# A change to a kernel

A Trainium2 kernel in raw Bass for eight cores. Each change is traced through the code before it is run; then its result is given, and at the end why.

## The inputs

From the reference program:

~~~python
D_MODEL = 1024
BATCH = 1
SEQ = 512
DEPTH = 1
CHUNK = 64
D_MIX = D_MODEL
D_SSM = D_MIX // 2
SSM_GROUP = 16
N_SSM_GROUPS = D_SSM // SSM_GROUP
SSM_STATE = 64
D_CONV = D_MIX - D_SSM
CONV_WIDTH = 31
D_IN_PROJ = D_SSM + 2 * D_CONV
PEER_HEADS = 8
PEER_KEYS = 128
PEER_EXPERTS = PEER_KEYS * PEER_KEYS
PEER_TOPK = 16
PEER_DKEY = 256
PEER_HALF = PEER_DKEY // 2
PEER_BLOCK = 128
EPS = 1e-6
DT_MIN = 0.001
DT_MAX = 0.1
kernel_name = "hybrid_s5_conformer_peer_block"
~~~

The reference program's inputs, by name, type and shape, before any split over the cores:

~~~text
x: float32 [1, 512, 1024]
norm1_g: float32 [1, 1024]
w_in: float32 [1, 1024, 1536]
lam_re: float32 [1, 32, 64]
lam_im: float32 [1, 32, 64]
log_dt: float32 [1, 32]
ssm_b_re: float32 [1, 32, 64, 16]
ssm_b_im: float32 [1, 32, 64, 16]
ssm_c_re: float32 [1, 32, 16, 64]
ssm_c_im: float32 [1, 32, 16, 64]
ssm_d: float32 [1, 512]
glu_w: float32 [1, 32, 16, 16]
glu_b: float32 [1, 512]
conv_w: float32 [1, 31, 512]
conv_b: float32 [1, 512]
conv_ln_g: float32 [1, 512]
conv_ln_b: float32 [1, 512]
w_out: float32 [1, 1024, 1024]
norm2_g: float32 [1, 1024]
peer_wq: float32 [1, 1024, 2048]
peer_k1: float32 [1, 128, 128]
peer_k2: float32 [1, 128, 128]
peer_u: float32 [1, 16384, 1024]
peer_v: float32 [1, 16384, 1024]
final_g: float32 [1024]
~~~

## The kernel

This version passes the check below. Parts that the changes do not touch are left out, as marked.

~~~python
from contextlib import ExitStack
import numpy as np
import concourse.bass as bass
from concourse import mybir
F32 = mybir.dt.float32
F32R = mybir.dt.float32r
U32 = mybir.dt.uint32
ALU = mybir.AluOpType
ACT = mybir.ActivationFunctionType
AX_X = mybir.AxisListType.X
CORES = 8
P = 128
D = 1024
T = 512
OWN = T // CORES
NC = D // P
BANK = 512
GROUPS, CH, STATE = 32, 16, 64
PAIRS = GROUPS // 2
D_SSM = GROUPS * CH
SUB = P // CH
NSUB = T // SUB
OWN_SUB = OWN // SUB
# ... lines 24 to 27 left out
HALF_SUB = SUB // 2
D_CONV = D - D_SSM
CT = D_CONV // P
WIDTH = 31
XC = 96
C0 = XC - OWN - (WIDTH - 1)
HEADS, KEYS, TOPK = 8, 128, 16
HP = HEADS // 2
EXPERTS = KEYS * KEYS
EPS = 1e-6
NEG = -3.0e38
U_SLOTS, V_SLOTS = 10, 11
BATCH = 4
V_LAG = BATCH + 1
ROUTE_AFTER = 1
# ... lines 43 to 49 stand in the diff
V_D = V_CW + CT * WIDTH
NV = V_D + CT
S_LR, S_LI, S_DT, S_BR, S_BI = (PAIRS * i for i in (0, 1, 2, 3, 3 + CH))
NS = S_BI + PAIRS * CH
PW = 2 * CH
QUADS = P // PW
TWO_PI = (6.28125, 0.0019350051879882812, 3.019916050e-07)
# ... lines 57 to 64 left out
REG_C = 21600
DVE_PARTS = 4
# ... lines 67 to 73 left out
    def step(self, ins):
        ins.then_inc(self.sem, 1)
        self.n += 1
        self.eng.wait_ge(self.sem, self.n)
# ... lines 78 to 83 left out
def build(nc, vecs, ssm, wdiag_d, cblk_d, bt_d, xw_d, xc_d, xr_d, winu_d, winc_d, wout_d, wq_d, bd_d, keys_d, g2_d, gf_d, u_tab, v_tab,
          out_d):
    with ExitStack() as ctx:
        def sb(name, shape, dt=F32):
            return ctx.enter_context(nc.sbuf_tensor(name, shape, dt))
        def sem(name):
            return ctx.enter_context(nc.semaphore(name))
        def sems(text):
            return map(sem, text.split())
# ... lines 93 to 99 stand in the diff
        keyT = sb("keyT", [P, 2, KEYS])
        bd = sb("bd", [P, CT, P])
        xr = sb("xr", [P, D])
        xn = sb("xn", [P, D])
        hc = sb("hc", [P, CT, XC])
        cv = sb("cv", [P, CT, OWN])
        cv_sq = sb("cv_sq", [P, CT, OWN])
        ln_std = sb("ln_std", [P, OWN])
        rstd = sb("rstd", [P, T // P])
        rstd_c = sb("rstd_c", [P, 1])
        ss2 = sb("ss2", [P, 4])
        x2T = sb("x2T", [P, NC, OWN])
        q_sb = sb("q_sb", [P, 4 * P])
        qT = sb("qT", [P, 2, P])
        dots = sb("dots", [P, HP, TOPK])
        gact = sb("gact", [P, HP, TOPK])
        gates = sb("gates", [P, HP, TOPK])
        eid = sb("eid", [P, HP, TOPK], U32)
        gstat = sb("gstat", [P, HP, 4])
# ... lines 119 to 142 stand in the diff
        own_s = [reg_b[:, i * 1024:(i + 1) * 1024].rearrange("p (a t) -> p a t", a=PAIRS) for i in range(4)]
        u_blk = own_s[3].rearrange("p (a q) t -> p a q t", q=QUADS)
        rot_a, rot_b = reg_b[:, 6656:7168], reg_b[:, 7168:7680]
        decay = reg_b[:, 6656:7680].rearrange("p (a t) -> p a t", a=PAIRS)
        wout = reg_b.rearrange("p (k n) -> p k n", k=NC)
        g2b, gfb, junk = (reg_b[:, i * 1024:(i + 1) * 1024] for i in range(3))
        v_lhs = reg_b[:, 3072:4096].rearrange("p (s k t) -> p s k t", s=LHS_SLOTS, k=BATCH)
# ... lines 150 to 158 left out
        topi = sb("topi", [P, 2, TOPK], U32)
        seli = sb("seli", [P, TOPK], U32)
        pos_u = sb("pos_u", [P, 2, TOPK], U32)
        TAB = PAIRS * (SUB + 1)
        with nc.sbuf_tensor("parts_c", [P, REG_C], F32R) as parts_c:
            pass
        reg_c = sb("reg_c", [P, REG_C])
# ... lines 166 to 177 left out
        rev_r, rev_i = (cut(PAIRS * SUB).rearrange("p (a k) -> p a k", a=PAIRS) for _ in range(2))
        small = cut(14 * PAIRS).rearrange("p (i a) -> p i a", i=14)
        m1_flat = cut(2 * PAIRS * P)
        m1 = m1_flat.rearrange("p (r a m) -> p r a m", r=2, a=PAIRS)
        ab_flat = cut(2 * PAIRS * P)
        ab_r, ab_i = (ab_flat[:, i * PAIRS * P:(i + 1) * PAIRS * P].rearrange("p (a j h) -> p a j h", a=PAIRS, j=SUB)
# ... lines 184 to 196 left out
        wdiag = reg_a[:, 8192:8192 + WIDTH * P].rearrange("p (k m) -> p k m", k=WIDTH)
        cprod = [reg_a[:, o:o + OWN * WIDTH].rearrange("p (t k) -> p t k", t=OWN) for o in (12288, 6144, 0)]
        wq = [reg[:, o:o + 4096].rearrange("p (k n) -> p k n", k=NC)
              for reg, o in ((reg_c, 0), (reg_a, 12288), (reg_a, 4096), (reg_a, 8192))]
        wq0_lo, wq0_hi = (parts_c[:, o:o + 4096].rearrange("p (k n) -> p k n", k=NC) for o in (0, 4096))
        x2_parts = parts_c[:, 8192:8192 + NC * P].rearrange("p (k e t) -> p k e t", k=NC, e=2)
        wc_hi, wc_lo = (parts_c[:, o:o + 4096].rearrange("p (a n) -> p a n", a=CT) for o in (9216, 13312))
        yc_hi, yc_lo = (parts_c[:, o:o + CT * P].rearrange("p (a e t) -> p a e t", a=CT, e=2) for o in (17408, 17920))
        uring = reg_c[:, 0:U_SLOTS * 1024].rearrange("p (s n) -> p s n", s=U_SLOTS)
        vring = reg_c[:, U_SLOTS * 1024:(U_SLOTS + V_SLOTS) * 1024].rearrange("p (s n) -> p s n", s=V_SLOTS)
        PS = ctx.enter_context(nc.psum_tensor("PS", [P, 8, BANK], F32))
        vec_in, prm_in, xc_in, misc_in, gb_in = sems("vec_in prm_in xc_in misc_in gb_in")
# ... lines 209 to 223 stand in the diff
        rev_done, abr_done, abi_done, turn_done, far_done, pw_done, ceff_done = sems(
            "rev_done abr_done abi_done turn_done far_done pw_done ceff_done")
        u_done, u_out, nat_out, uto_done, uto_out, own_in_done, bu_done, v_read = sems(
            "u_done u_out nat_out uto_done uto_out own_in_done bu_done v_read")
        scan_done, own_done, m1_part, m1_out, ut_done, us_out, z_done, z_read, hom_done = sems(
            "scan_done own_done m1_part m1_out ut_done us_out z_done z_read hom_done")
        y_done, y_out, gate_done, gsig_done, ys_done = sems("y_done y_out gate_done gsig_done ys_done")
        xcs_done, xcsq_done, msc_done, stdc_done, rstdc_done, v_done, g_done, gs_done, h_done, ht_done, hc_done = sems(
            "xcs_done xcsq_done msc_done stdc_done rstdc_done v_done g_done gs_done h_done ht_done hc_done")
        own_used, cv_done, mean_done, cen_done, cvsq_done, var_done, lnstd_done, hn_done, yc_done = sems(
            "own_used cv_done mean_done cen_done cvsq_done var_done lnstd_done hn_done yc_done")
        wo_done, x2_done, ss2_done, std2_done, rstd2_done, x2t_done, x2t_out, xn_done = sems(
            "wo_done x2_done ss2_done std2_done rstd2_done x2t_done x2t_out xn_done")
        q_done, q_out, qt_done, qt_out, s_done, s_used, top_done, eid_done, negmax_done, exp_done = sems(
            "q_done q_out qt_done qt_out s_done s_used top_done eid_done negmax_done exp_done")
        dots_done, gelu_done, lhs_done, v_used, u_used, peer_done, fin_done, fss_done, fstd_done, y_ready = sems(
            "dots_done gelu_done lhs_done v_used u_used peer_done fin_done fss_done fstd_done y_ready")
        out_stored = sem("out_stored")
        cprod_done, cprod_act, fss_sum, fgain_done, fgain_pool, frstd_done, y_scaled = sems(
# ... lines 243 to 247 left out
        def taps_of(a):
            own = hc[:, a, C0:C0 + OWN]
            w = vec[:, V_CW + a * WIDTH:V_CW + (a + 1) * WIDTH].rearrange("p (o k) -> p o k", o=1)
            return (bass.AP(tensor=own.tensor, offset=own.offset, ap=[*own.ap, [1, WIDTH]]),
                    w.broadcast_to([P, OWN, WIDTH]))
        def outer(k, c0):
            n = k.shape[-1]
            return (k.rearrange("p a (k o) -> p a k o", o=1).broadcast_to([P, PAIRS, n, CH]),
                    prm[:, c0:c0 + PAIRS * CH].rearrange("p (a o h) -> p a o h", a=PAIRS, o=1).broadcast_to(
                        [P, PAIRS, n, CH]))
        def turn_on(tt, step, r, i, n, more, ta, tb):
            lo, hi = slice(1, more + 1), slice(n + 1, n + more + 1)
            wr, wi = (x[:, :, n:n + 1].broadcast_to([P, PAIRS, more]) for x in (r, i))
            ta, tb = (x.rearrange("p (a k) -> p a k", a=PAIRS) for x in (ta, tb))
            tt(r[:, :, hi], r[:, :, lo], wr, ALU.mult)
            tt(ta, i[:, :, lo], wi, ALU.mult)
            tt(i[:, :, hi], r[:, :, lo], wi, ALU.mult)
            step(tt(tb, i[:, :, lo], wr, ALU.mult))
            tt(r[:, :, hi], r[:, :, hi], ta, ALU.subtract)
            step(tt(i[:, :, hi], i[:, :, hi], tb, ALU.add))
        def turn_back(tt, step, half):
# ... lines 269 to 273 left out
            step(tt(re, re, im, ALU.subtract))
            tt(s_r, s_r, s, ALU.mult)
            step(tt(s_i, s_i, c, ALU.mult))
            return tt(s_r, s_r, s_i, ALU.add)
        @block.sync
        def _(sp):
            for k in range(NC):
                sp.dma_start(xw[:, k, :], xw_d[:, k, :]).then_inc(chunk_in[k], 16)
                if k == 0:
                    sp.dma_start(vec[:], vecs).then_inc(vec_in, 16)
                sp.dma_start(winu[:, k, :], winu_d[:, k, :]).then_inc(chunk_in[k] if k else w0_in, 16)
# ... lines 285 to 288 left out
            sp.dma_start(xc, xc_d).then_inc(xc_in, 16)
# ... lines 290 to 293 left out
            sp.wait_ge(u_done, 4)
# ... lines 295 to 316 left out
        def _(pool):
            pool.iota(tab["kk"], [[0, PAIRS], [1, SUB + 1]], base=0, channel_multiplier=0,
                      allow_small_or_imprecise_dtypes=True).then_inc(pool_chain, 1)
            for at, n, base, each in ((0, OWN, 1, 1), (OWN, RUN, 0, SUB), (OWN + RUN, RUNS, 0, SUB * RUN)):
                pool.iota(steps[:, at:at + n], [[each, n]], base=base, channel_multiplier=0,
                          allow_small_or_imprecise_dtypes=True).then_inc(pool_chain, 1)
            pool.memset(ident[:], 0.0).then_inc(pool_chain, 1)
# ... lines 324 to 329 stand in the diff
            pool.wait_ge(pool_chain, 6)
            pool.affine_select(out=ident[:], in_=ident[:], compare_op=ALU.not_equal, fill=1.0, base=0,
                               pattern=[[-1, P]], channel_multiplier=1).then_inc(const_ok, 1)
            pool.affine_select(out=pair_eye[:], in_=pair_eye[:], compare_op=ALU.not_equal, fill=1.0, base=0,
                               pattern=[[-1, OWN]], channel_multiplier=1).then_inc(pool_chain, 1)
            pool.wait_ge(pool_chain, 7)
            pool.affine_select(out=pair_eye[:], in_=pair_eye[:], compare_op=ALU.not_equal, fill=1.0, base=-OWN,
# ... lines 337 to 355 stand in the diff
                pool.memset(far[:, :, 0:1], one)
                ins = pool.tensor_copy(far[:, :, 1:2], turn[:, :, OWN:OWN + 1])
            step(ins)
            for n, more in ((1, 1), (2, 2), (4, RUNS - 1 - 4)):
                turn_on(tt, step, far_r, far_i, n, more, spare[:, 0:PAIRS * more], spare[:, 384:384 + PAIRS * more])
            pool.wait_ge(mag_done, 1)
# ... lines 362 to 367 left out
            for half in range(2):
                pool.wait_ge(scan_done, half + 1)
                turn_back(tt, step, half).then_inc(own_done, 1)
            pool.wait_ge(hc_done, 1)
            for a in (3, 2):
                tt(cprod[a - 1], *taps_of(a), ALU.mult).then_inc(cprod_done, 1)
# ... lines 374 to 384 stand in the diff
            for kind, n in order:
                hp, k = divmod(n, TOPK)
                if kind == "u":
                    if k % 8 == 0:
                        pool.wait_ge(eid_done, n // 8 + 1)
                    s = n_u % U_SLOTS
# ... lines 391 to 402 left out
            pool.wait_ge(fin_done, 1)
            pool.wait_ge(gb_in, 32)
            tt(junk[0:OWN, 0:BANK], xr[0:OWN, 0:BANK], gfb[0:OWN, 0:BANK], ALU.mult).then_inc(fgain_pool, 1)
        @block.scalar
        def _(act):
            act.wait_ge(warm_zero, 1)
# ... lines 409 to 422 stand in the diff
            act.activation(small[:, 0, :], prm[:, S_DT:S_DT + PAIRS], ACT.Exp).then_inc(dt_done, 1)
            for k in range(1, 3):
                window_chunk(k)
            act.wait_ge(angle_done, 1)
            act.activation(tab["mag"], tab["exps"], ACT.Exp).then_inc(trig_done, 1)
            act.activation(tab["sin"], tab["red"], ACT.Sin).then_inc(trig_done, 1)
            act.activation(tab["sinh"], tab["half"], ACT.Sin).then_inc(trig_done, 1)
            for k in range(3, NC):
                window_chunk(k)
            act.wait_ge(exps_done, 1)
            for a in range(PAIRS):
                ins = act.activation(mags[:, a, :], steps[:], ACT.Exp, scale=small[:, 1, a:a + 1])
# ... lines 435 to 452 stand in the diff
            for j2 in range(2):
                act.activation(
                    uT.rearrange("p a (c j i) -> p j a c i", c=OWN_SUB, j=2)[:, j2],
                    PS[:, 4 + 2 * j2, :].rearrange("p (i a c) -> p a c i", i=HALF_SUB, a=CT)[:, :, 32 - OWN_SUB:32],
                    ACT.Copy).then_inc(uto_out, 1)
            def decay_table(n):
                act.wait_ge(m1_part, nth_table(n))
                act.activation(m1[:, n // 4, (n % 4) * 4:(n % 4) * 4 + 4, :].rearrange("p a m -> p (a m)"),
                               PS[:, 6 + n % 2, :], ACT.Copy).then_inc(m1_out, 1)
            def sub_inputs(n):
                act.wait_ge(ut_done, n + 1)
                for e in range(2):
                    for j2 in range(2):
                        src = PS[e * 64:(e + 1) * 64, 6 + n % 2, :].rearrange("p (a j c) -> p a j c", a=4, j=2)
                        dst = u_sub[j2 * 64:(j2 + 1) * 64].rearrange("p (a e) c -> p a e c", e=2)
                        act.activation(dst[:, 4 * n:4 * n + 4, e, 0:PAST], src[:, :, j2, 0:PAST], ACT.Copy
# ... lines 469 to 473 left out
            act.activation(g_sig, PS[0:XC, 5, :], ACT.Sigmoid, scale=rstd_c[0:XC]).then_inc(gs_done, 1)
            act.wait_ge(ht_done, 1)
            act.activation(hc[:].rearrange("p a t -> p (a t)"), PS[:, 7, 0:CT * XC], ACT.Copy).then_inc(hc_done, 1)
            act.wait_ge(hc_done, 1)
            for k in range(WIDTH):
                ins = act.activation(cprod[0][:, :, k], hc[:, 1, C0 + k:C0 + k + OWN], ACT.Copy,
                                     scale=vec[:, V_CW + WIDTH + k:V_CW + WIDTH + k + 1])
# ... lines 481 to 484 left out
            for a in range(CT):
                act.activation(y_sig[:, a, :], PS[:, 3, a * OWN:(a + 1) * OWN], ACT.Sigmoid,
                               bias=vec[:, V_GB + a:V_GB + a + 1]).then_inc(gsig_done, 1)
            act.activation(warm[:], epsc[:], ACT.Sqrt)
            def wq_parts(lo, hi):
                for k in range(lo, hi):
                    act.wait_ge(wq0_in[k // CT], 16)
                    act.activation(wq0_hi[:, k], wq[0][:, k], ACT.Copy).then_inc(hi_done, 1)
            act.wait_ge(wout_in[1], 16)
            for n in range(2 * CT):
                h, a = divmod(n, CT)
                half = slice(h * BANK, (h + 1) * BANK)
                act.activation(wc_hi[:, a, half], wout[:, CT + a, half], ACT.Copy).then_inc(hi_done, 1)
# ... lines 498 to 502 left out
            act.activation(ln_std[:], PS[:, 7, OWN:2 * OWN], ACT.Sqrt, bias=epsc[:]).then_inc(lnstd_done, 1)
            act.wait_ge(hn_done, 1)
            for a in range(CT):
                act.activation(yc[:, a], cv[:, a, :], ACT.Silu, bias=vec[:, V_LB + a:V_LB + a + 1],
                               scale=vec[:, V_LG + a:V_LG + a + 1]).then_inc(yc_done, 1)
            act.activation(warm[:], epsc[:], ACT.Sqrt)
# ... lines 509 to 513 left out
            act.activation(ss2[:, 1:2], ss2[:, 0:1], ACT.Sqrt, bias=epsc[:], scale=1.0 / D).then_inc(std2_done, 1)
            act.wait_ge(rstd2_done, 1)
            def query(hp):
                act.wait_ge(q_done, hp + 1)
                rows = slice(0, P if hp == 0 else OWN)
                act.activation(q_sb[rows], PS[rows, hp % 2, :], ACT.Copy, scale=ss2[rows, 2:3]).then_inc(q_out, 1)
                act.wait_ge(qt_done, hp + 1)
                act.activation(qT[:].rearrange("p i n -> p (i n)"), PS[:, 2, 0:2 * P], ACT.Copy).then_inc(qt_out, 1)
            def exps(hp):
                act.wait_ge(negmax_done, hp + 1)
                act.activation(gates[:, hp, :], selv[:, hp, :], ACT.Exp, bias=gstat[:, hp, 0:1]).then_inc(exp_done, 1)
# ... lines 525 to 528 left out
            for b in range(BATCHES):
                hp, i = divmod(b, PER_HP)
                act.wait_ge(dots_done, b + 1)
                part = slice(i * BATCH, (i + 1) * BATCH)
                act.activation(gact[:, hp, part], dots[:, hp, part], ACT.Gelu).then_inc(gelu_done, 1)
                if i == ROUTE_AFTER and hp + 1 < HP:
                    exps(hp + 1)
            act.activation(warm[:], epsc[:], ACT.Sqrt)
# ... lines 537 to 543 left out
            act.activation(ss2[0:OWN, 1:2], ss2[0:OWN, 2:3], ACT.Sqrt, bias=ss2[0:OWN, 3:4], scale=1.0 / D
                           ).then_inc(fstd_done, 1)
            act.wait_ge(frstd_done, 1)
            act.wait_ge(fgain_done, 1)
            act.activation(junk[0:OWN, BANK:D], junk[0:OWN, BANK:D], ACT.Copy, scale=ss2[0:OWN, 2:3]
                           ).then_inc(y_scaled, 1)
            act.wait_ge(y_scaled, 1)
# ... lines 551 to 580 stand in the diff
                for j in range(HALF_SUB):
                    for a in range(CT):
                        for j2 in range(2):
                            rows = slice(j2 * 64 + 32, j2 * 64 + 64)
                            mm = pe.transpose(PS[:, 4 + 2 * j2, (j * CT + a) * 32:(j * CT + a + 1) * 32],
                                              u_nat[rows, j, a * P:(a + 1) * P], ident[rows, rows])
                mm.then_inc(uto_done, 1)
            def own_states():
                pe.wait_ge(u_out, 4)
# ... lines 590 to 597 left out
            def transposes(i):
# ... lines 599 to 606 left out
                for a in range(4):
                    if a == 0 and kind == "table":
                        pe.wait_ge((abr_done, abi_done)[n // 4], 1)
                    if kind == "table":
                        src = (ab_r, ab_i)[n // 4][:, (n % 4) * 4 + a].rearrange("p j h -> p (j h)")
                    else:
                        src = u_sb[:, 2 * (4 * n + a):2 * (4 * n + a) + 2].rearrange("p g j h -> p (g j h)")
                    mm = pe.transpose(bank[:, a * P:(a + 1) * P], src, ident[:])
                mm.then_inc(m1_part if kind == "table" else ut_done, 1)
            def conv_product(half, k):
                if k == 0:
                    pe.wait_ge(winc_in[1 - half], 16)
                mm = pe.matmul(PS[0:XC, 4 + half, :], xc[:, k, :], winc[:, 1 - half, k, :],
# ... lines 620 to 622 left out
            def sub_states(half):
                pe.wait_ge(us_out, 8 * (half + 1))
                pe.wait_ge(v_read, 2)
                for ri in range(2):
                    for g in range(half * GROUPS // 2, (half + 1) * GROUPS // 2):
# ... lines 628 to 631 left out
            pe.wait_ge(xcs_done, 1)
# ... lines 633 to 637 left out
            pe.wait_ge(std_done, 1)
# ... lines 639 to 674 left out
            for a in range(CT):
                mm = pe.transpose(PS[:, 7, a * XC:(a + 1) * XC], h_sb[:, a * P:(a + 1) * P], ident[0:XC, 0:XC])
# ... lines 677 to 687 left out
            def taps(lo, hi):
                for k in range(lo, hi):
# ... lines 690 to 723 left out
            def turn_x2(h):
                pe.wait_ge(x2_done, h + 1)
                for k in range(CT):
                    c = h * BANK + k * P
                    mm = pe.transpose(PS[:, 6 + h, k * OWN:(k + 1) * OWN], xr[0:OWN, c:c + P], ident[0:OWN, 0:OWN])
                mm.then_inc(x2t_done, 1)
# ... lines 730 to 736 stand in the diff
                    if h == 1 and a == 1:
                        turn_x2(0)
                mm.then_inc(wo_done, 1)
            def first_queries():
                for k in range(NC):
                    if k == TURN_AT:
                        turn_x2(1)
                    if k % CT == 0:
                        pe.wait_ge(x2t_out, k // CT + 1)
# ... lines 746 to 752 stand in the diff
                mm.then_inc(q_done, 1)
            def queries(hp):
                if hp == 0:
                    first_queries()
                    return
                pe.wait_ge(wq_in[hp], 16)
# ... lines 759 to 800 left out
        def _(dve):
            ch = Chain(dve, dve_chain)
            step = ch.step
            tt, ts, stt = dve.tensor_tensor, dve.tensor_scalar, dve.scalar_tensor_tensor
            dt, lrdt, lidt, den, fr, fi, t1, t2, nr, t3, t4, zero, nfr, nfi = (small[:, i, :] for i in range(14))
            lr, li = prm[:, S_LR:S_LR + PAIRS], prm[:, S_LI:S_LI + PAIRS]
# ... lines 807 to 819 stand in the diff
            tt(lrdt, lr, dt, ALU.mult)
            step(tt(lidt, li, dt, ALU.mult))
            dve.sem_inc(exps_done, 1)
            tt(tab["exps"], per_k(lrdt), tab["kk"], ALU.mult)
            step(tt(tab["phi"], per_k(lidt), tab["kk"], ALU.mult))
            step(ts(tab["turns"], tab["phi"], 0.15915494309189535, MAGIC, ALU.mult, ALU.add))
            step(ts(tab["turns"], tab["turns"], -MAGIC, None, ALU.add))
            step(stt(tab["red"], tab["turns"], -TWO_PI[0], tab["phi"], ALU.mult, ALU.add))
            step(stt(tab["phi"], tab["turns"], -TWO_PI[1], tab["red"], ALU.mult, ALU.add))
# ... lines 829 to 836 stand in the diff
            tt(tab["pr"], tab["mag"], tab["cos"], ALU.mult)
            step(tt(tab["pi"], tab["mag"], tab["sin"], ALU.mult))
            a_i = tab["pi"][:, :, 1]
            ts(nr, tab["pr"][:, :, 1], -1.0, None, ALU.add)
            tt(t1, lr, lr, ALU.mult)
            step(tt(t2, li, li, ALU.mult))
            step(tt(den, t1, t2, ALU.add))
# ... lines 844 to 848 left out
            tt(fr, t1, t2, ALU.add)
            step(tt(fi, t3, t4, ALU.subtract))
            tt(fr, fr, den, ALU.mult)
            step(tt(fi, fi, den, ALU.mult))
            ts(nfr, fr, -1.0, None, ALU.mult)
            step(ts(nfi, fi, -1.0, None, ALU.mult))
            for j in range(SUB):
                dve.tensor_copy(rev_r[:, :, j], tab["pr"][:, :, SUB - 1 - j])
# ... lines 857 to 875 stand in the diff
            def per_m(x):
                return x.rearrange("p (a m) -> p a m", m=1).broadcast_to([P, PAIRS, PW])
            dve.wait_ge(cb_in, 32)
# ... lines 879 to 896 stand in the diff
            dve.wait_ge(uto_out, 2)
            for q in range(QUADS):
                rows = slice(q * PW, (q + 1) * PW)
                ins = dve.tensor_copy(u_blk[rows, :, q, :], uT[rows])
            ins.then_inc(own_in_done, 1)
            tt(u_skip, uT, vec[:, V_D:V_D + CT].rearrange("p (a o) -> p a o", o=1).broadcast_to([P, CT, OWN]), ALU.mult
               ).then_inc(own_in_done, 1)
            step(tt(t8, *outer(rev_i, S_BI), ALU.mult))
            tt(ab_r, ab_r, t8, ALU.subtract).then_inc(abr_done, 1)
            def by_bank(x):
                return x.rearrange("p (b q) t -> p b q t", q=QUADS)
            for half in range(2):
# ... lines 909 to 919 left out
                tt(d_r, d_r, r_r, ALU.add)
                step(tt(d_i, d_i, r_i, ALU.subtract))
                flat_d_r, flat_r_r, flat_d_i, flat_r_i, factors = (x[:, mine].rearrange("p a t -> p (a t)")
                                                                   for x in (*own_s, decay))
                dve.tensor_tensor_scan(flat_r_r, factors, flat_d_r, 0.0, ALU.mult, ALU.add)
                dve.tensor_tensor_scan(flat_r_i, factors, flat_d_i, 0.0, ALU.mult, ALU.add).then_inc(scan_done, 1)
            tt(c_eff[:, 1], c_in[:, 0], per_m(nfi), ALU.mult)
            step(tt(c_in[:, 1], c_in[:, 1], per_m(nfr), ALU.mult))
            step(tt(c_eff[:, 1], c_eff[:, 1], c_in[:, 1], ALU.add))
            dve.sem_inc(ceff_done, 1)
            def before_own(half):
# ... lines 931 to 935 left out
                n_r, n_i = (x[:, mine].rearrange("p a (o r) -> p a o r", o=1).broadcast_to([P, HALF, RUNS, RUN])
# ... lines 937 to 942 left out
                step(dve.tensor_reduce(s_run.rearrange("p i a q -> p (i a q)"),
                                       z_prod.rearrange("p i a (q r) -> p (i a q) r", r=RUN), AX_X, ALU.add))
                tt(s_run[:, 0], s_run[:, 0], s_run[:, 1], ALU.subtract)
                step(tt(s_run[:, 2], s_run[:, 2], s_run[:, 3], ALU.add))
# ... lines 947 to 949 left out
                step(dve.tensor_reduce(s_red, s_far, AX_X, ALU.add))
                tt(s_0[:, 0, mine], s_red[:, 0], s_red[:, 1], ALU.subtract)
                step(tt(s_0[:, 1, mine], s_red[:, 2], s_red[:, 3], ALU.add))
                st_r, st_i = (s_0[:, i, mine].rearrange("p (a m) -> p a m", m=1).broadcast_to([P, HALF, PW])
# ... lines 954 to 961 left out
                tt(c_in[:, 0, mine], c_in[:, 0, mine], t_r, ALU.add)
                tt(c_in[:, 1, mine], c_in[:, 1, mine], t_i, ALU.subtract).then_inc(hom_done, 1)
# ... lines 964 to 967 left out
            stt(h_sb, PS[0:XC, 4, :], rstd_c[0:XC], g_sig, ALU.mult, ALU.mult).then_inc(h_done, 1)
# ... lines 969 to 972 left out
            step(dve.tensor_reduce(cv[:, 1, :], cprod[0], AX_X, ALU.add))
            dve.wait_ge(cprod_done, 1)
            step(dve.tensor_reduce(cv[:, 3, :], cprod[2], AX_X, ALU.add))
# ... lines 976 to 981 left out
            step(dve.tensor_reduce(cv[:, 2, :], cprod[1], AX_X, ALU.add))
            dve.wait_ge(dconv_done, 1)
            def bias(lo, hi):
                return vec[:, V_CB + lo:V_CB + hi].rearrange("p (a o) -> p a o", o=1).broadcast_to([P, hi - lo, OWN])
            tt(cv[:, 0:1], PS[:, 7, 0:OWN].rearrange("p (a t) -> p a t", a=1), bias(0, 1), ALU.add)
            tt(cv[:, 1:CT], cv[:, 1:CT], bias(1, CT), ALU.add).then_inc(cv_done, 1)
            def per_a(x):
# ... lines 989 to 995 stand in the diff
            wq_rests(0, DVE_PARTS)
            dve.wait_ge(lnstd_done, 1)
            step(dve.reciprocal(ln_std[:], ln_std[:]))
            dve.wait_ge(cvsq_done, 1)
            dve.wait_ge(cen_done, 1)
            tt(cv[:], cv[:], per_a(ln_std[:]), ALU.mult).then_inc(hn_done, 1)
            for a in range(CT):
                dve.wait_ge(yc_done, a + 1)
                twice = yc[:, a].rearrange("p (o t) -> p o t", o=1).broadcast_to([P, 2, OWN])
                step(dve.tensor_copy(yc_hi[:, a], twice))
                tt(yc_lo[:, a], twice, yc_hi[:, a].bitcast(F32), ALU.subtract).then_inc(yc_cut, 1)
            def x2t_half(h):
                gains = vec[:, V_G2 + h * CT:V_G2 + (h + 1) * CT].rearrange("p (k o) -> p k o", o=1)
                return (PS[:, 6 + h, 0:CT * OWN].rearrange("p (k t) -> p k t", k=CT),
                        gains.broadcast_to([P, CT, OWN]))
            dve.wait_ge(misc_in, 48)
            for h in range(2):
                half = slice(h * BANK, (h + 1) * BANK)
                dve.wait_ge(wo_done, h + 1)
                tt(xr[:, half], PS[:, 4 + h, :], xr[:, half], ALU.add).then_inc(x2_done, 1)
# ... lines 1016 to 1019 left out
                for k in range(CT):
                    ins = stt(x2_parts[:, h * CT + k, 1], x2t_ps[:, k], vec[:, V_G2 + h * CT + k:V_G2 + h * CT + k + 1],
                              x2_parts[:, h * CT + k, 0].bitcast(F32), ALU.mult, ALU.subtract)
# ... lines 1023 to 1034 left out
            def top8(n, values, index, src, cut):
                part = slice(8 * n, 8 * n + 8)
                rows = range(len(src))
                for j in rows:
                    ins = dve.max(values[j][:, part], src[j])
                stage(ins)
                for j in rows:
                    ins = dve.max_index(index[j][:, part], values[j][:, part], src[j])
                    if n == 0:
                        ins = dve.match_replace(cut[j], values[j][:, part], src[j], NEG)
                stage(ins)
            def experts(hp, n):
                part = slice(8 * n, 8 * n + 8)
                ts(pos_u[:, 0, part], seli[:, part], 4, None, ALU.logical_shift_right)
                stage(ts(pos_u[:, 1, part], seli[:, part], TOPK - 1, None, ALU.bitwise_and))
                stage(dve.tensor_copy(pos_f[:, :, part], pos_u[:, :, part]))
                eq8 = eq[:, :, part]
                stage(tt(eq8, pos_f[:, :, part].rearrange("p i (k o) -> p i k o", o=1).broadcast_to([P, 2, 8, TOPK]),
                         iota16[:].rearrange("p (a b j) -> p a b j", a=1, b=1).broadcast_to([P, 2, 8, TOPK]),
                         ALU.is_equal))
                stage(tt(eq8, eq8, topf.rearrange("p i (o j) -> p i o j", o=1).broadcast_to([P, 2, 8, TOPK]),
                         ALU.mult))
                stage(dve.tensor_reduce(e12[:, :, part], eq8, AX_X, ALU.add))
                stt(eid[:, hp, part], e12[:, 0, part], float(KEYS), e12[:, 1, part], ALU.mult, ALU.add
                    ).then_inc(eid_done, 1)
            def route(hp):
# ... lines 1061 to 1068 left out
                stage(tt(cand.rearrange("p (i j) -> p i j", i=TOPK),
                         topv[:, 0].rearrange("p (i j) -> p i j", j=1).broadcast_to([P, TOPK, TOPK]),
                         topv[:, 1].rearrange("p (i j) -> p i j", i=1).broadcast_to([P, TOPK, TOPK]), ALU.add))
                top8(0, [selv[:, hp]], [seli[:]], [cand], [cand_cut])
                experts(hp, 0)
                ts(gstat[:, hp, 0:1], selv[:, hp, 0:1], -1.0, None, ALU.mult)
# ... lines 1075 to 1078 left out
            def dot(hp, k):
# ... lines 1080 to 1082 left out
                ins = stt(uring[:, s, :], uring[:, s, :], 1.0, xn[:], ALU.mult, ALU.mult, accum_out=dots[:, hp, k:k + 1])
                ins.then_inc(u_used, 1)
                n_u += 1
            def normalise(hp):
                dve.wait_ge(exp_done, hp + 1)
                step(dve.tensor_reduce(gstat[:, hp, 1:2], gates[:, hp, :], AX_X, ALU.add))
                step(dve.reciprocal(gstat[:, hp, 2:3], gstat[:, hp, 1:2]))
            def weights(b):
                hp, i = divmod(b, PER_HP)
                part = slice(i * BATCH, (i + 1) * BATCH)
                dve.wait_ge(gelu_done, b + 1)
                step(stt(gates[:, hp, part], gates[:, hp, part], gstat[:, hp, 2:3], gact[:, hp, part], ALU.mult,
# ... lines 1095 to 1097 left out
                tt(v_lhs[:, b % LHS_SLOTS], pair_eye[:].rearrange("p (o t) -> p o t", o=1).broadcast_to([P, BATCH, OWN]),
                   gates[:, hp, part].rearrange("p (k o) -> p k o", o=1).broadcast_to([P, BATCH, OWN]), ALU.mult
# ... lines 1100 to 1103 left out
            stt(xn[:], xr[:], ss2[:, 2:3], g2b, ALU.mult, ALU.mult).then_inc(xn_done, 1)
# ... lines 1105 to 1116 left out
            for h in range(2):
                half = slice(h * BANK, (h + 1) * BANK)
                dve.wait_ge(peer_done, h + 1)
                tt(xr[0:OWN, half], PS[0:OWN, 4 + h, :], xr[0:OWN, half], ALU.add).then_inc(fin_done, 1)
            second = slice(BANK, D)
# ... lines 1122 to 1124 left out
            ts(ss2[0:OWN, 3:4], ss2[0:OWN, 0:1], 1.0 / D, EPS, ALU.mult, ALU.add).then_inc(fss_sum, 1)
# ... lines 1126 to 1129 left out
            ts(junk[0:OWN, 0:BANK], junk[0:OWN, 0:BANK], ss2[0:OWN, 2:3], None, ALU.mult).then_inc(y_ready, 1)
def kernel(**inputs):
# ... lines 1132 to 1135 left out
    def channels(v):
        return v.reshape(-1, P).T
# ... lines 1138 to 1152 left out
    taps[range(P), :, range(P)] = layer["conv_w"].T[:P]
    cw = layer["conv_w"].T.reshape(CT, P, WIDTH).transpose(1, 0, 2).reshape(P, -1)
# ... lines 1155 to 1157 left out
    log_dt = np.broadcast_to(layer["log_dt"][:, None], (GROUPS, STATE))
# ... lines 1159 to 1165 left out
    keys = np.stack([layer["peer_k1"].T, layer["peer_k2"].T], axis=1)
    shared = {
# ... lines 1168 to 1170 left out
        "winu": chunks(layer["w_in"][:, :D_SSM]),
# ... lines 1172 to 1175 left out
        "g2": np.broadcast_to(layer["norm2_g"], (P, D)), "gf": np.broadcast_to(a["final_g"], (P, D)),
# ... lines 1177 to 1179 left out
    padded = np.concatenate([np.zeros((T - OWN, D), np.float32), x])
    sub_order = [*range(PAST - 1, -1, -1), *range(PAST, NSUB)]
    in_maps = []
    for c in range(CORES):
        window = padded[c * OWN:c * OWN + T]
        own = {
            "xw": window.reshape(NSUB, 2, HALF_SUB, NC, P)[sub_order].transpose(4, 3, 2, 1, 0).reshape(P, NC, T),
            "xc": window[T - XC:].reshape(XC, NC, P).transpose(2, 1, 0),
            "xr": np.concatenate([window[T - OWN:]] * 2),
# ... lines 1189 to 1193 left out
    out = nc.dram_tensor("out", (OWN, D), F32, kind="ExternalOutput").ap()
    build(nc, args["vecs"], args["ssm"], args["wdiag"], args["cblk"], args["bt"], args["xw"], args["xc"], args["xr"],
          args["winu"], args["winc"], args["wout"], args["wq"], args["bd"], args["keys"], args["g2"], args["gf"], args["u_tab"], args["v_tab"], out)
    result = run_bass_kernel_spmd(nc, in_maps, core_ids=list(range(CORES)))
    return np.concatenate([r["out"] for r in result.results])[None]
~~~

## The check

Each version is built for the chip and then run in the instruction-level simulator with its race detector on. The run must end, and the outputs must be finite and agree with the reference within bounds. A version can fail by a data race, a semaphore race, a deadlock, NaN or inf, wrong values, a read of memory that it has not written, or a refusal by the build. The simulator fills memory that was never written with NaN and refuses most reads of bytes that still belong to an earlier tile.

## Change 1, to the kernel above

~~~diff
--- before.py
+++ after.py
@@ -43,7 +43,6 @@
 BATCHES = HP * TOPK // BATCH
 PER_HP = TOPK // BATCH
 LHS_SLOTS = 4
-RING = 4
 HALF = PAIRS // 2
 V_G1, V_G2, V_LG, V_LB, V_CB, V_GB = 0, 8, 16, 20, 24, 28
 V_CW = 32
@@ -93,7 +92,8 @@
         vec = sb("vec", [P, NV])
         ident = sb("ident", [P, P])
         mean_w = sb("mean_w", [P, P])
-        ones = sb("ones", [P, 1])
+        ones = sb("ones", [P, 32])
+        nth = sb("nth", [P, 1])
         epsc = sb("epsc", [P, 1])
         iota16 = sb("iota16", [P, TOPK])
         pair_eye = sb("pair_eye", [P, OWN])
@@ -119,24 +119,21 @@
         warm = sb("warm", [P, 1])
         steps = sb("steps", [P, N_MAGS])
         yc = sb("yc", [P, CT, OWN])
-        with nc.sbuf_tensor("parts", [P, 4 * 4096], F32R) as parts:
-            pass
         reg_a = sb("reg_a", [P, 4 * 4096])
         xw = reg_a[:, 0:4096].rearrange("p (k t) -> p k t", k=NC)
         winu = reg_a[:, 4096:8192].rearrange("p (k n) -> p k n", k=NC)
         winc = reg_a[:, 8192:16384].rearrange("p (h k n) -> p h k n", h=2, k=NC)
-        ring = parts[:, 12288:16384].rearrange("p (s i n) -> p s i n", s=RING, i=2)
-        x_lo, w_lo = (parts[:, o:o + 4096].rearrange("p (k n) -> p k n", k=NC) for o in (0, 4096))
+        xg = reg_a[:, 12288:16384].rearrange("p (k t) -> p k t", k=NC)
         u_sb = reg_a[:, 0:2048].rearrange("p (g j h) -> p g j h", g=GROUPS, j=4)
         u_sub = reg_a[:, 2048:4096].rearrange("p (g c) -> p g c", g=GROUPS)
         u_nat = reg_a[:, 4096:6144].rearrange("p (j n) -> p j n", j=4)
+        sq_part = reg_a[:, 4096:4096 + T]
         z_prod = reg_a[:, 4096:4096 + 4 * HALF * PAST].rearrange("p (i a c) -> p i a c", i=4, a=HALF)
         yT = reg_a[:, 2048:2304].rearrange("p (a t) -> p a t", a=CT)
         y_sig = reg_a[:, 2304:2560].rearrange("p (a t) -> p a t", a=CT)
         ys2 = reg_a[:, 2560:3072].rearrange("p (a e t) -> p a e t", a=CT, e=2)
         reg_b = sb("reg_b", [P, 8192])
         sq = reg_b[:, 0:4096].rearrange("p (k t) -> p k t", k=NC)
-        sq_sum = sq[:, 0, :]
         xc = reg_b[:, 4096:4864].rearrange("p (k t) -> p k t", k=NC)
         xc_sq = reg_b[:, 4864:5632].rearrange("p (k t) -> p k t", k=NC)
         g_sig, h_sb = reg_b[0:XC, 5632:6144], reg_b[0:XC, 6144:6656]
@@ -209,15 +206,15 @@
         chunk_in = [sem(f"chunk_in{k}") for k in range(NC)]
         w0_in = sem("w0_in")
         yc_cut, wq_lo_done, x2t_whole = sems("yc_cut wq_lo_done x2t_whole")
-        hi_done, x_lo_done, w_lo_done, chunk_used = sems("hi_done x_lo_done w_lo_done chunk_used")
+        xg_done, hi_done, w_lo_done = sems("xg_done hi_done w_lo_done")
         winc_in = [sem(f"winc_in{k}") for k in range(2)]
         wout_in = [sem(f"wout_in{k}") for k in range(2)]
         wq0_in = [sem(f"wq0_in{k}") for k in range(2)]
         wq_in = [sem(f"wq_in{k}") for k in range(HP)]
         const_ok, dve_chain, pool_chain, pool_tables = sems(
             "const_ok dve_chain pool_chain pool_tables")
-        sq_done, sq_added, ms_done, std_done, rstd_done = sems(
-            "sq_done sq_added ms_done std_done rstd_done")
+        sq_done, sq_added, sq_out, ms_done, std_done, rstd_done = sems(
+            "sq_done sq_added sq_out ms_done std_done rstd_done")
         cb_in, warm_zero, wdiag_in, dconv_done = sems("cb_in warm_zero wdiag_in dconv_done")
         dt_done, exps_done, angle_done, trig_done, mag_done = sems(
             "dt_done exps_done angle_done trig_done mag_done")
@@ -324,6 +321,7 @@
             pool.memset(pair_eye[:], 0.0).then_inc(pool_chain, 1)
             pool.memset(ones[:], 1.0).then_inc(const_ok, 1)
             pool.memset(epsc[:], EPS).then_inc(const_ok, 1)
+            pool.memset(nth[:], 1.0 / 32).then_inc(const_ok, 1)
             pool.memset(mean_w[:], 1.0 / D_CONV).then_inc(const_ok, 1)
             pool.iota(iota16[:], [[1, TOPK]], base=0, channel_multiplier=0,
                       allow_small_or_imprecise_dtypes=True).then_inc(const_ok, 1)
@@ -337,19 +335,6 @@
                                pattern=[[-1, OWN]], channel_multiplier=1).then_inc(const_ok, 1)
             chain = Chain(pool, pool_tables)
             step, tt = chain.step, pool.tensor_tensor
-            for k in range(NC):
-                pool.wait_ge(hi_done, 2 * k + 2)
-                pool.tensor_tensor(w_lo[:, k], winu[:, k, :], ring[:, k % RING, 1].bitcast(F32), ALU.subtract
-                                   ).then_inc(w_lo_done, 1)
-            pool.wait_ge(sq_done, NC)
-            for n in (4, 2):
-                step(tt(sq[:, 0:n, :], sq[:, 0:n, :], sq[:, n:2 * n, :], ALU.add))
-            tt(sq_sum, sq_sum, sq[:, 1, :], ALU.add).then_inc(sq_added, 1)
-            t8 = m1_flat[:, PAIRS * P:].rearrange("p (a k h) -> p a k h", a=PAIRS, k=SUB)
-            pool.wait_ge(rev_done, 1)
-            tt(ab_i, *outer(rev_r, S_BI), ALU.mult)
-            step(tt(t8, *outer(rev_i, S_BR), ALU.mult))
-            tt(ab_i, ab_i, t8, ALU.add).then_inc(abi_done, 1)
             pool.wait_ge(turn_done, 1)
             for near, far, turn, one in ((near_r, far_r, turn_r, 1.0), (near_i, far_i, turn_i, 0.0)):
                 pool.tensor_copy(near, turn[:, :, 0:OWN:SUB])
@@ -374,11 +359,11 @@
             for n in range(2 * CT):
                 h, a = divmod(n, CT)
                 half = slice(h * BANK, (h + 1) * BANK)
-                pool.wait_ge(hi_done, 2 * NC + n + 1)
+                pool.wait_ge(hi_done, n + 1)
                 tt(wc_lo[:, a, half], wout[:, CT + a, half], wc_hi[:, a, half].bitcast(F32), ALU.subtract
                    ).then_inc(w_lo_done, 1)
             for k in range(DVE_PARTS, NC):
-                pool.wait_ge(hi_done, 2 * NC + 2 * CT + k + 1)
+                pool.wait_ge(hi_done, 2 * CT + k + 1)
                 tt(wq0_lo[:, k], wq[0][:, k], wq0_hi[:, k].bitcast(F32), ALU.subtract).then_inc(w_lo_done, 1)
             n_u = n_v = 0
             pool.wait_ge(y_done, 1)
@@ -409,14 +394,9 @@
             act.activation(warm[:], warm[:], ACT.Exp)
             act.wait_ge(vec_in, 16)
             def window_chunk(k):
-                if k >= RING:
-                    act.wait_ge(chunk_used, k - RING + 1)
                 act.wait_ge(chunk_in[k], 32 if k else 16)
-                act.activation(ring[:, k % RING, 0], xw[:, k, :], ACT.Copy, scale=vec[:, V_G1 + k:V_G1 + k + 1]
-                               ).then_inc(hi_done, 1)
-                if k == 0:
-                    act.wait_ge(w0_in, 16)
-                act.activation(ring[:, k % RING, 1], winu[:, k, :], ACT.Copy).then_inc(hi_done, 1)
+                act.activation(xg[:, k, :], xw[:, k, :], ACT.Copy, scale=vec[:, V_G1 + k:V_G1 + k + 1]
+                               ).then_inc(xg_done, 1)
                 act.activation(sq[:, k, :], xw[:, k, :], ACT.Square).then_inc(sq_done, 1)
             window_chunk(0)
             act.wait_ge(prm_in, 16)
@@ -435,18 +415,20 @@
             ins.then_inc(mag_done, 1)
             act.wait_ge(xc_in, 16)
             act.activation(xc_sq, xc, ACT.Square).then_inc(xcsq_done, 1)
-            act.wait_ge(const_ok, 6)
+            act.wait_ge(const_ok, 7)
             act.activation(warm[:], epsc[:], ACT.Sqrt)
+            act.wait_ge(sq_added, 2)
+            act.activation(sq_part, PS[:, 7, :], ACT.Copy).then_inc(sq_out, 1)
             act.wait_ge(ms_done, 1)
-            act.activation(rstd[:], PS[:, 7, 0:T // P], ACT.Sqrt, bias=epsc[:], scale=1.0 / D).then_inc(std_done, 1)
+            act.activation(rstd[:], PS[:, 6, 8:8 + T // P], ACT.Sqrt, bias=epsc[:], scale=1.0 / D).then_inc(std_done, 1)
             act.wait_ge(msc_done, 1)
             act.activation(rstd_c[0:XC], PS[0:XC, 6, 0:1], ACT.Sqrt, bias=epsc[0:XC], scale=1.0 / D
                            ).then_inc(stdc_done, 1)
             act.wait_ge(rstd_done, 1)
             act.wait_ge(u_done, 4)
-            for j in range(2):
+            for j in range(T // P):
                 act.activation(u_nat[:, j, :], PS[:, j, :], ACT.Copy, scale=rstd[:, j:j + 1]).then_inc(nat_out, 1)
-            for j in range(2):
+            for j in range(T // P):
                 act.activation(u_sb[:, :, j, :], PS[:, j, :].rearrange("p (g h) -> p g h", g=GROUPS), ACT.Copy,
                                scale=rstd[:, j:j + 1]).then_inc(u_out, 1)
             act.wait_ge(uto_done, 1)
@@ -551,30 +533,36 @@
             act.dma_start(out_d[:, BANK:D], junk[0:OWN, BANK:D]).then_inc(out_stored, 16)
         @block.tensor
         def _(pe):
+            def square_sums(half):
+                pe.wait_ge(const_ok, 7)
+                for q in range(4):
+                    k = half * 4 + q
+                    pe.wait_ge(sq_done, k + 1)
+                    mm = pe.matmul(PS[q * 32:(q + 1) * 32, 7, :], ones[:], sq[:, k, :], start=(half == 0),
+                                   stop=(half == 1))
+                mm.then_inc(sq_added, 1)
             for k in range(NC):
-                hi = ring[:, k % RING]
-                pe.wait_ge(hi_done, 2 * k + 2)
-                for part in range(3):
-                    if part == 1:
-                        pe.wait_ge(x_lo_done, k + 1)
-                    if part == 2:
-                        pe.wait_ge(w_lo_done, k + 1)
-                    for j in range(4):
-                        mm = pe.matmul(PS[:, j, :], (x_lo[:, k] if part == 1 else hi[:, 0])[:, j * P:(j + 1) * P],
-                                       w_lo[:, k] if part == 2 else hi[:, 1], start=(k == 0 and part == 0),
-                                       stop=(k == NC - 1 and part == 2))
-                        if k == NC - 1 and part == 2:
-                            mm.then_inc(u_done, 1)
-                if k < NC - RING:
-                    mm.then_inc(chunk_used, 1)
-            pe.wait_ge(const_ok, 6)
-            pe.wait_ge(sq_added, 1)
+                pe.wait_ge(xg_done, k + 1)
+                if k == 0:
+                    pe.wait_ge(w0_in, 16)
+                else:
+                    pe.wait_ge(chunk_in[k], 32)
+                if k == 5:
+                    square_sums(0)
+                if k == NC - 1:
+                    square_sums(1)
+                for j in range(4):
+                    mm = pe.matmul(PS[:, j, :], xg[:, k, j * P:(j + 1) * P], winu[:, k, :], start=(k == 0),
+                                   stop=(k == NC - 1))
+                    if k == NC - 1:
+                        mm.then_inc(u_done, 1)
+            pe.wait_ge(sq_out, 1)
             for j in range(T // P):
-                mm = pe.matmul(PS[:, 7, j:j + 1], sq_sum[:, j * P:(j + 1) * P], ones[:], start=True, stop=True)
+                mm = pe.matmul(PS[:, 6, 8 + j:9 + j], sq_part[:, j * P:(j + 1) * P], nth[:], start=True, stop=True)
             mm.then_inc(ms_done, 1)
             pe.wait_ge(xcsq_done, 1)
             for k in range(NC):
-                mm = pe.matmul(PS[0:XC, 6, 0:1], xc_sq[:, k, :], ones[:], start=(k == 0), stop=(k == NC - 1))
+                mm = pe.matmul(PS[0:XC, 6, 0:1], xc_sq[:, k, :], ones[:, 0:1], start=(k == 0), stop=(k == NC - 1))
             mm.then_inc(msc_done, 1)
             def own_inputs():
                 pe.wait_ge(nat_out, 4)
@@ -730,7 +718,7 @@
             for h in range(2):
                 for a in range(CT):
                     pe.wait_ge(yc_cut, a + 1)
-                    pe.wait_ge(w_lo_done, NC + h * CT + a + 1)
+                    pe.wait_ge(w_lo_done, h * CT + a + 1)
                     project(h, wc_hi[:, a], yc_hi[:, a])
                     project(h, wc_hi[:, a], yc_lo[:, a])
                     mm = project(h, wc_lo[:, a], yc_hi[:, a], stop=(a == CT - 1))
@@ -746,7 +734,7 @@
                     if k < DVE_PARTS:
                         pe.wait_ge(wq_lo_done, k + 1)
                     else:
-                        pe.wait_ge(w_lo_done, NC + 2 * CT + k - DVE_PARTS + 1)
+                        pe.wait_ge(w_lo_done, 2 * CT + k - DVE_PARTS + 1)
                     for n, w in enumerate((wq0_hi, wq0_lo)):
                         mm = pe.matmul(PS[:, 0, :], x2_parts[:, k].rearrange("p e t -> p (e t)"), w[:, k],
                                        start=(k == 0 and n == 0), stop=(k == NC - 1 and n == 1))
@@ -807,13 +795,6 @@
             def per_k(x):
                 return x.rearrange("p (a k) -> p a k", k=1).broadcast_to([P, PAIRS, SUB + 1])
             dve.memset(warm[:], 0.0).then_inc(warm_zero, 1)
-            def window_rest(k):
-                dve.wait_ge(vec_in, 16)
-                dve.wait_ge(hi_done, 2 * k + 1)
-                dve.wait_ge(sq_done, k + 1)
-                stt(x_lo[:, k], xw[:, k, :], vec[:, V_G1 + k:V_G1 + k + 1], ring[:, k % RING, 0].bitcast(F32),
-                    ALU.mult, ALU.subtract).then_inc(x_lo_done, 1)
-            window_rest(0)
             dve.wait_ge(prm_in, 16)
             dve.wait_ge(dt_done, 1)
             dve.wait_ge(pool_chain, 1)
@@ -829,8 +810,6 @@
             step(stt(tab["red"], tab["turns"], -TWO_PI[2], tab["phi"], ALU.mult, ALU.add))
             step(ts(tab["red"], tab["red"], PI_IN, -PI_IN, ALU.min, ALU.max))
             ts(tab["half"], tab["red"], 0.5, None, ALU.mult).then_inc(angle_done, 1)
-            for k in (1, 2):
-                window_rest(k)
             dve.wait_ge(trig_done, 3)
             step(tt(tab["cos"], tab["sinh"], tab["sinh"], ALU.mult))
             step(ts(tab["cos"], tab["cos"], -2.0, 1.0, ALU.mult, ALU.add))
@@ -857,19 +836,15 @@
                 ins = dve.tensor_copy(rev_i[:, :, j], tab["pi"][:, :, SUB - 1 - j])
             step(ins)
             dve.sem_inc(rev_done, 1)
-            for k in (3, 4):
-                window_rest(k)
+            dve.wait_ge(xcsq_done, 1)
+            dve.wait_ge(vec_in, 16)
+            tt(xc, xc, vec[:, V_G1:V_G1 + NC].rearrange("p (k o) -> p k o", o=1).broadcast_to([P, NC, XC]), ALU.mult
+               ).then_inc(xcs_done, 1)
             dve.tensor_copy(turn_r[:, :, 0:SUB + 1], tab["cos"])
             step(dve.tensor_copy(turn_i[:, :, 0:SUB + 1], tab["sin"]))
             for n in (8, 16, 32):
-                if n > 8:
-                    window_rest(5 if n == 16 else 6)
                 turn_on(tt, step, turn_r, turn_i, n, n, rot_a[:, 0:PAIRS * n], rot_b[:, 0:PAIRS * n])
             dve.sem_inc(turn_done, 1)
-            window_rest(7)
-            dve.wait_ge(xcsq_done, 1)
-            tt(xc, xc, vec[:, V_G1:V_G1 + NC].rearrange("p (k o) -> p k o", o=1).broadcast_to([P, NC, XC]), ALU.mult
-               ).then_inc(xcs_done, 1)
             step(dve.memset(zero, 0.0))
             step(dve.tensor_copy(decay, tab["mag"][:, :, 1:2].broadcast_to([P, PAIRS, OWN])))
             step(dve.tensor_copy(decay[:, :, 0], zero))
@@ -879,18 +854,15 @@
             tt(c_eff[:, 0], c_in[:, 0], per_m(fr), ALU.mult)
             step(tt(c_eff[:, 1], c_in[:, 1], per_m(fi), ALU.mult))
             step(tt(c_eff[:, 0], c_eff[:, 0], c_eff[:, 1], ALU.subtract))
+            t8 = m1_flat[:, PAIRS * P:].rearrange("p (a k h) -> p a k h", a=PAIRS, k=SUB)
+            tt(ab_i, *outer(rev_r, S_BI), ALU.mult)
+            step(tt(t8, *outer(rev_i, S_BR), ALU.mult))
+            tt(ab_i, ab_i, t8, ALU.add).then_inc(abi_done, 1)
             dve.wait_ge(std_done, 1)
             dve.reciprocal(rstd[:], rstd[:]).then_inc(rstd_done, 1)
-            dve.wait_ge(rstd_done, 1)
-            dve.wait_ge(u_done, 4)
-            for j in range(2, 4):
-                ts(u_nat[:, j, :], PS[:, j, :], rstd[:, j:j + 1], None, ALU.mult).then_inc(nat_out, 1)
-            for j in range(2, 4):
-                ts(u_sb[:, :, j, :], PS[:, j, :].rearrange("p (g h) -> p g h", g=GROUPS), rstd[:, j:j + 1], None, ALU.mult
-                   ).then_inc(u_out, 1)
             dve.wait_ge(stdc_done, 1)
             dve.reciprocal(rstd_c[0:XC], rstd_c[0:XC]).then_inc(rstdc_done, 1)
-            dve.wait_ge(sq_added, 1)
+            dve.wait_ge(sq_added, 2)
             step(dve.memset(u_blk, 0.0))
             t8 = m1_flat[:, 0:PAIRS * P].rearrange("p (a k h) -> p a k h", a=PAIRS, k=SUB)
             tt(ab_r, *outer(rev_r, S_BR), ALU.mult)
@@ -989,7 +961,7 @@
                 return x.rearrange("p (o t) -> p o t", o=1).broadcast_to([P, CT, OWN])
             def wq_rests(lo, hi):
                 for k in range(lo, hi):
-                    dve.wait_ge(hi_done, 2 * NC + 2 * CT + k + 1)
+                    dve.wait_ge(hi_done, 2 * CT + k + 1)
                     tt(wq0_lo[:, k], wq[0][:, k], wq0_hi[:, k].bitcast(F32), ALU.subtract).then_inc(wq_lo_done, 1)
             dve.wait_ge(mean_done, 1)
             tt(cv[:], cv[:], per_a(PS[:, 7, 0:OWN]), ALU.subtract).then_inc(cen_done, 1)
~~~

### Trace

1. Hunks in order.
- `RING` goes.
- `ones` becomes [P,32] and `nth` [P,1] is new.
- `parts`, `ring`, `x_lo`, `w_lo` and `sq_sum` go. `xg` (reg_a 12288:16384) and `sq_part` (reg_a 4096:4608) come.
- Semaphores: `xg_done` and `sq_out` in; `x_lo_done` and `chunk_used` out.
- Pool: one memset of `nth`; the `w_lo`, `sq` and `ab_i` work goes.
- Pool, DVE and PE thresholds on `hi_done` and `w_lo_done` are shifted.
- ACT: `window_chunk` writes `xg`; a copy of bank 7 to `sq_part` is added; `rstd` reads bank 6 columns 8:12; ACT does all four `u_nat` and `u_sb`.
- PE: plain fp32 window product, `square_sums` into bank 7, ms into bank 6 columns 8..11, msc into bank 6 column 0.
- DVE: `window_rest` goes, the `xc` scaling moves earlier, `ab_i` arrives, and the `u_nat`/`u_sb` halves go.

2. `const_ok`. The increments are: ones, epsc, nth, mean_w, iota16, the ident select, and the last pair_eye select. That makes 7, matching both `wait_ge(const_ok, 7)` lines. `pool_chain` gets no new increment, so its 6 and 7 stand.

3. Shifted counts. `hi_done` formerly got 16 from the window, then 8 for wc, then wq. Now `n + 1` and `2 * CT + k + 1` drop exactly 16. `w_lo_done` loses 8, and PE's `h * CT + a + 1` and `2 * CT + k - DVE_PARTS + 1` drop 8. The last one, k=7: 8+3+1=12, and Pool produces 8+4=12. The counts agree.

4. Window product. At k=0 ACT waits `chunk_in[0]` 16, writes `xg[:,0]` and increments `xg_done` to 1. PE waits that and `w0_in` 16. At k=3 and k=7, PE waits `xg_done` 4 and 8 and `chunk_in[k]` 32, which covers xw and winu. Each `xg` slice is private, so dropping the ring wait `chunk_used` leaves no reuse. Does `xg` meet the load of `winc[:,1]`, the same bytes? The old ring had exactly that extent and was read until `u_done` 4; SP has `sp.wait_ge(u_done, 4)`, with the loads around it left out. Nothing printed puts a load ahead of it.

5. Square sums. At k=5 PE writes chunks 0..3 to rows 0:32, 32:64, 64:96, 96:128 of bank 7 with `start=True`. At k=7 chunks 4..7 go to the same rows with `start=False`. Does each start clear its neighbour? The Trainium skill's PSUM page gives the zero region as the bank times the written quadrants, and each output is one whole quadrant, so no. Each quadrant holds 32 copies of its sum; 128 rows times 1/32 gives the total over the eight chunks. The value is right, and `scale=1.0 / D` follows.

6. `sq_part` over `winu[:,0]`. ACT writes it after `sq_added` 2, whose matmul is issued after the k=0 products; the TensorE page states that matmuls complete in program order, so those reads are over. Later `u_nat[:,0]` reuses these bytes, but ACT has waited `ms_done` first. `u_sb` overlays xw, whose readers are now ACT alone, before `sq_done` 8. This place closes.

7. `ms` and `msc`. PE runs, for j=0..3, `PS[:, 6, 8 + j:9 + j]`, then `mm.then_inc(ms_done, 1)`, then `pe.wait_ge(xcsq_done, 1)`, then eight matmuls into `PS[0:XC, 6, 0:1]`. ACT runs `act.wait_ge(ms_done, 1)` and reads `PS[:, 6, 8:8 + T // P]`. Can the read and the eight writes coincide? The bytes differ: column 0 against 8..11. The bank is one, and quadrants 0..2 are shared. The only wait on PE between them is `xcsq_done`, raised by ACT before its Sqrt warm-up, before `sq_out`, and so already 1 when `ms_done` rises. Nothing makes PE wait for `std_done` before the msc group; the printed `pe.wait_ge(std_done, 1)` stands later. ACT's read is therefore released at the instant PE goes on to write the same bank. In the old code ms lay in bank 7 and msc in bank 6, so the two accesses were apart. The PSUM page says that a TensorE write and a ScalarE read in one bank and quadrant collide even at disjoint columns, and that the hardware does not arbitrate. This is an unordered bank conflict.

8. Data of that bank: the msc start clears bits in quadrants 0..2 but not the data of columns 8..11, so values survive if the collision is disregarded.

9. DVE `ab_i`. `t8` is the second half of m1_flat; PE waits `abi_done` before the table, and ACT's m1 write follows `m1_part`, so the bytes are free. The second `t8` rebinding uses the first half. `rev_r` and `rev_i` are DVE's own, closed by `step(ins)`. The memset of `u_blk` over sq 6 and 7 waits `sq_added` 2, after PE's last read.

10. Waiting cycle? ACT's window needs `angle_done`, which DVE raises after `dt_done`, already given by ACT. DVE's `xcsq_done` wait needs ACT past the mags, which needs `exps_done`, raised earlier. PE's `square_sums(1)` needs sq 8, given by ACT before it waits `sq_added`. `rstd_done` and `stdc_done` chain without a loop: ACT does stdc before waiting `rstd_done`, and DVE's reciprocal needs only `std_done`. No cycle shows. `nat_out` and `u_out` reach 4 from ACT alone, matching PE's waits of 4.

11. Forecast. Counts, values and overlays hold. The outstanding fault is bank 6: PE's msc writes and ACT's ms read share bank and quadrants with no ordering, and they are adjacent in time on every schedule. The doubt is whether the detector judges by bank or by bytes; the check counts a PSUM bank conflict as a data race, so a failure there is the likelier result.

Verdict before the run: it fails with a data race (chance of passing: 35 in 100).

### Result

The version failed with a data race.

~~~text
RaceCondition: Single-core race (core 0)
READ(steps) without proper synchronization with prior op WRITE(steps) which is Pool instruction #7, but this READ is only synchronized with Pool instructions through #6.
Prior Instruction I-102 :  PL Iota out=[dt.float32@steps_set:[[79, 128], [1, 64]]] pattern=[[1, 64]] base=1 channel_multiplier=0  update:S[pool_chain]++1
Current Instruction I-749 : ACT Activation wait:S[exps_done]>=1 out=[dt.float32@reg_c_set+16448:[[21600, 128], [1, 79]]] in=[dt.float32@steps_set:[[79, 128], [1, 79]], 0, dt.float32@reg_c_set+4464:[[21600, 128], [1, 1]], 0] func=ActivationFunctionType.Exp 
~~~

## Trying a fix

ACT's Exp into `mags` reads all 79 columns of `steps`. Pool #7 is the iota that writes columns 0 to 63, but ACT is ordered only through Pool #6, the `kk` iota: DVE waits `pool_chain` 1 and then raises `exps_done`. Before the change, ACT's `window_chunk(4)` waited `chunk_used` 1; PE raised it after `w_lo_done` 1, and Pool raised that after all its iotas. Removing that chain removed the accidental ordering. ACT must now wait for Pool directly: `pool_chain` 4 covers `kk` and all three `steps` iotas, 6 also the two memsets. A wait at the reader keeps the new window product intact. Step 7 names a separate missing order in bank 6; PE needs `std_done` before the msc writes.

~~~diff
--- before.py
+++ after.py
@@ -411,4 +411,5 @@
                 window_chunk(k)
             act.wait_ge(exps_done, 1)
+            act.wait_ge(pool_chain, 6)
             for a in range(PAIRS):
                 ins = act.activation(mags[:, a, :], steps[:], ACT.Exp, scale=small[:, 1, a:a + 1])
@@ -561,4 +562,5 @@
                 mm = pe.matmul(PS[:, 6, 8 + j:9 + j], sq_part[:, j * P:(j + 1) * P], nth[:], start=True, stop=True)
             mm.then_inc(ms_done, 1)
+            pe.wait_ge(std_done, 1)
             pe.wait_ge(xcsq_done, 1)
             for k in range(NC):
~~~

Six increments come before Pool's own wait for 6, so the new ACT wait covers every `steps` write and depends on no ACT result. PE's early `std_done` wait follows `ms_done`, which is all that ACT needs to raise it, so no cycle arises, and the bank 6 accesses become ordered. The remaining risk is another accidental order lost with the old chain, above all in scratch whose definition is left out, such as `spare`. Success is more likely than not. Chance of passing: 75 in 100.

The patched version passed the check.

The run confirms that the race on `steps` is gone; the patched version was not run on a chip. The patch cures it. ACT's wait for 6 also covers the two memsets, which `steps` does not need. PE's `std_done` wait orders the bank 6 read before the msc writes and gives up that overlap. No run tested that hunk alone, so it does not show that the check needed it. What was said of `spare` guesses at left-out lines.

## Why change 1 failed

The rule that decides the case is that a wait covers what its signaller had itself waited for before signalling, and nothing that another engine does later. It follows from the message read with the code. Before the change the reads were protected by the window ring alone, through Pool's own `pool.wait_ge(pool_chain, 7)` ahead of its window work.

The Trainium skill's architecture page says that engines run in parallel and synchronise only through semaphores, so a chip also gives no guarantee here, and late iotas would give wrong `mags`. That the iotas do come late is not run.

The trace in hindsight. The forecast of a data race was right, but by a wrong cause: step 7's bank 6 conflict decided it, and the message names `steps`. Step 4 examined the dropped `chunk_used` for buffer reuse alone and did not follow the order it carried to Pool's iotas. Step 2 looked at Pool's own waits on `pool_chain`, but not at DVE's wait for 1.

Step 11 is false: "The outstanding fault is bank 6" leaves out the race on `steps`. Its clause "the check counts a PSUM bank conflict as a data race" has no support either: the printed check names data races and does not mention PSUM banks. The skill's PSUM page supports the danger on a chip. Whether the detector reports it is open, since the failing run stopped at another pair and the patched version orders the two accesses through `std_done`.

To carry over. When a change deletes a semaphore wait, list every earlier access on other engines that this wait ordered through its signallers, and check that each later conflicting access (here the read of `steps`) is still ordered after it, directly or through other engines' waits.
